# A change to a kernel

A Trainium2 kernel in raw Bass. Each change is traced through the code before it is run; then its result is given, and at the end why.

## The inputs

From the reference program:

~~~python
D_MODEL = 1024
BATCH = 1
SEQ = 512
DEPTH = 2
CHUNK = 64
EPS = 1e-6
HEAD_DIM = 64
H_A = D_MODEL // (2 * HEAD_DIM)
A_PREV_CHUNKS = 8
MAX_REL_DIST = 256
H_B = D_MODEL // (2 * HEAD_DIM)
H_B_KV = H_B // 4
B_WINDOW = 128
B_PREV_CHUNKS = B_WINDOW // CHUNK
ATTN_PROJ = 3 * H_A * HEAD_DIM + H_B * HEAD_DIM + 2 * H_B_KV * HEAD_DIM
D_INNER = 2 * D_MODEL
SSM_HEAD_DIM = 64
SSM_HEADS = D_INNER // SSM_HEAD_DIM
SSM_GROUPS = 4
SSM_STATE = 128
SSM_CONV = 4
SSD_CHUNK = 64
SSM_CONV_CH = D_INNER + 2 * SSM_GROUPS * SSM_STATE
SSM_PROJ = D_INNER + SSM_CONV_CH + SSM_HEADS
D_FF = ((8 * D_MODEL // 3 + 127) // 128) * 128
FFN_CONV = 3
N_A_LAYERS = DEPTH // 2
N_B_LAYERS = DEPTH - N_A_LAYERS
CONV_WIDTH = 31
DIFF_HEADS = 8
DIFF_HEAD_DIM = 64
DIFF_V_DIM = 2 * DIFF_HEAD_DIM
ROT_DIM = DIFF_HEAD_DIM // 4
ROPE_THETA = 500000.0
Q_BLOCK = 128
MEM_TOKENS = 256
MEM_HEADS = 4
MEM_HEAD_DIM = D_MODEL // MEM_HEADS
FFN_HIDDEN = -(-(8 * D_MODEL) // (3 * 256)) * 256
def setup_inputs(seed=0):
    out = dict(first_inputs(seed))
    for name, value in second_inputs(seed + 1).items():
        if name != "x":
            out[name + "_2"] = value
    return out
def setup_inputs(seed=0):
    import zlib
    import numpy as np
    out = dict(_drawn_inputs(seed))
    spreads = {}
    factors = {'q_norm_a': 7.153,
     'k_norm_a': 7.672,
     'q_norm_b': 5.0,
     'k_norm_b': 4.255,
     'ffn_conv_b': 3.245,
     'norm_mix_2': 5.823,
     'norm_mem_2': 8.0,
     'norm_ffn_2': 4.509,
     'norm_final_2': 25.63,
     'conv_b_pw1_2': 8.0,
     'conv_b_dw_2': 4.812,
     'conv_ln_g_2': 4.957,
     'conv_ln_b_2': 8.0,
     'conv_b_pw2_2': 5.491,
     'kv_norm_2': 6.828,
     'diff_lambda_q1_2': 3.634,
     'diff_lambda_k1_2': 7.067,
     'diff_lambda_k2_2': 7.846,
     'diff_subln_g_2': 170.124,
     'sinks': 64.0}
    for name, (base, spread) in spreads.items():
        noise = np.random.default_rng([zlib.crc32(name.encode()), seed]).standard_normal(out[name].shape)
        drawn = base * np.exp(spread * noise) if base else spread * noise
        out[name] = __import__('jax').numpy.asarray(drawn.astype(out[name].dtype))
    for name, factor in factors.items():
        out[name] = (out[name] * factor).astype(out[name].dtype)
    return out
~~~

## The kernel

This version passes the check below. Parts that the changes do not touch are left out, as marked.

~~~python
import math
from contextlib import ExitStack
import numpy as np
import concourse.bass as bass
from concourse import mybir
F32 = mybir.dt.float32
F32R = mybir.dt.float32r
BF16 = mybir.dt.bfloat16
I32 = mybir.dt.int32
ALU = mybir.AluOpType
ACT = mybir.ActivationFunctionType
AX_X = mybir.AxisListType.X
ds = bass.ds
P = 128
# ... lines 15 to 17 left out
NT = S // P
# ... lines 19 to 25 left out
M = 256
CONVW = 31
# ... lines 28 to 34 left out
PROBS = 4
# ... lines 36 to 98 left out
class Unit:
    def __init__(self, scores, nk, scale, sink=None, rel=None):
        self.scores, self.nk, self.scale, self.sink, self.rel = scores, nk, scale, sink, rel
# ... lines 102 to 109 left out
def build(nc, A, out, stages=ALL):
# ... lines 111 to 113 left out
    with ExitStack() as ctx:
# ... lines 115 to 134 left out
        ident = sb("ident", [P, P])
# ... lines 136 to 156 left out
        a_prob_t = sb("a_prob_t", [P, PROBS, S])
        a_pt_t = sb("a_pt_t", [P, 2, S])
        a_stat = sb("a_stat", [P, 5, 64])
        v_tmp = a_prob_t[:, 0:2, :]
        q_root_t = a_prob_t[:, 2:4, :]
# ... lines 162 to 172 left out
        rel_dram = nc.dram_tensor("rel_table", [8, 767], F32)
# ... lines 174 to 194 left out
        o_diag = a_pt_t
# ... lines 196 to 207 left out
        c_s = a_pt_t
# ... lines 209 to 230 left out
        bank = [ctx.enter_context(nc.psum_tensor(f"bank{i}", [P, 512], F32)) for i in range(8)]
        NORM_BANK = bank[7]
# ... lines 233 to 252 left out
        a_score, a_max, a_exp, a_prob, a_turn, a_pt, a_pv, a_oh, a_ol = (
            sem(n) for n in ("a_score", "a_max", "a_exp", "a_prob", "a_turn", "a_pt", "a_pv", "a_oh", "a_ol"))
# ... lines 255 to 258 left out
        def score_bank(n, peers):
            return bank[((0, 1, 2, 7) if peers == 1 else (0, 1, 2, 4))[n % 4]]
        def turned_bank(k, peers):
            return bank[3 + k % 2 if peers == 1 else 3]
        def attn_units():
            units, turns, groups = [], [], []
            for pair in range(8):
                first = len(units)
                for half in range(2):
                    lo, hi = 64 * half, 64 * half + 64
                    for t in range(NT):
                        if pair < 4:
                            h, kc, nk, k0 = 2 * pair + half, 4 + pair, P * (t + 1), 0
                            vcol = h * 64
                            bias = [(flip[:], rel[:, h % 4, 512 - P * t:640], 0, nk),
                                    (ident_b[:], masks_b[:, 0, :], nk - P, P)]
                        else:
                            h, kc = 4 * half + pair - 4, 12
                            nk, k0 = (P, 0) if t == 0 else (2 * P, P * (t - 1))
                            vcol = 512 + 64 * half
                            bias = [(ident_b[:], alibi_b[:, h, 256 - nk:256], 0, nk)]
                        qc = pair if pair < 4 else 8 + pair - 4
                        scores = [(qk[lo:hi, qc, t * P:(t + 1) * P], qk[lo:hi, kc, k0:k0 + nk], 0, nk)] + bias
                        u = Unit(scores, nk, 0.125, None if pair < 4 else sink_c[:, h:h + 1],
                                 h if pair < 4 else None)
                        u.pv = [(v_tok[:, k0 // P + kt, vcol:vcol + 64], kt, pair, lo, hi, t)
                                for kt in range(nk // P)]
                        units.append(u)
                groups.append((first, len(units), [pair]))
            return units, groups
        UNITS = {"attn": attn_units()}
        def mem_units():
            units, groups = [], []
            for h in range(KD // 2):
                first = len(units)
                for t in range(NT):
                    scores = [(m_q[:, 2 * h + k, t * P:(t + 1) * P], m_k[:, 2 * h + k, :], 0, M) for k in range(2)]
                    u = Unit(scores, M, 0.0625)
                    u.pv = [(m_v[:, kt, (2 * h + d) * P:(2 * h + d + 1) * P], kt, 2 * h + d, 0, P, t)
                            for d in range(2) for kt in range(M // P)]
                    units.append(u)
                groups.append((first, len(units), [2 * h, 2 * h + 1]))
            return units, groups
        UNITS["mem"] = mem_units()
        def diff_units():
            units, groups = [], []
            for h in range(KD):
                first = len(units)
                for t in range(NT):
                    nk = P * (t + 1)
                    for comp in range(2):
                        lo, hi = 64 * comp, 64 * comp + 64
                        u = Unit([(d_q[lo:hi, h, t * P:(t + 1) * P], d_k[lo:hi, h, 0:nk], 0, nk),
                                  (ident_b[:], masks_b[:, 1, :], nk - P, P)], nk, 0.125)
                        u.pv = [(d_v[:, kt, h * P:(h + 1) * P], kt, h, 0, P, t) for kt in range(t + 1)]
                        units.append(u)
                groups.append((first, len(units), [h]))
            return units, groups
# ... lines 317 to 343 left out
        def _(sp):
            def load_stream(st):
                w = A["w_" + st.name]
                def turn(i, chunks):
                    for j in range(chunks):
                        k = 0
                        for t, nb in enumerate(st.slabs):
                            o = j * st.per + t
                            slot = (st.slab0 + o) % SLOTS
                            sp.wait_ge(w_split, st.slab0 + o + 1 + i * 4 * st.per)
                            src = w[ds(4 * i + j, 1), :, k * P:(k + nb) * P] if not isinstance(i, int) \
                                else w[4 * i + j:4 * i + j + 1, :, k * P:(k + nb) * P]
                            sp.dma_start(w_raw[:, slot, 0:nb * P], src.rearrange("a p n -> (a p) n")) \
                                .then_inc(w_landed[slot], 16)
                            k += nb
                turns = st.chunks // 4
                with sp.Fori(0, turns) as i:
                    turn(i, 4)
                if st.chunks % 4:
                    turn(turns, st.chunks % 4)
# ... lines 364 to 366 left out
        def _(pool):
            pool.memset(ident[:], 0.0).then_inc(init_done, 1)
# ... lines 369 to 372 left out
            pool.affine_select(out=ident[:], in_=ident[:], compare_op=ALU.not_equal, fill=1.0, base=0,
# ... lines 374 to 379 left out
            def split_stream(st, first=None):
                def turn(i, chunks, between=None):
                    for j in range(chunks):
                        for t, nb in enumerate(st.slabs):
                            o = j * st.per + t
                            if between is not None and o == SLOTS:
                                between()
                            s = st.slab0 + o
                            slot = s % SLOTS
                            n = slice(0, nb * P)
                            pool.wait_ge(w_half, s + 1 + i * 4 * st.per)
                            pool.tensor_tensor(w_lo[:, slot, n], w_raw[:, slot, n], w_hi[:, slot, n].bitcast(F32),
                                               ALU.subtract).then_inc(w_split, 1)
                turns = st.chunks // 4
                if first is not None:
                    turn(0, 4, first)
                    if 4 * st.per <= SLOTS:
                        first()
                with pool.Fori(0 if first is None else 1, turns) as i:
                    turn(i, 4)
                if st.chunks % 4:
                    turn(turns, st.chunks % 4)
            def memory_lower(l):
                def do():
                    pool.wait_ge(m_half, kv_round(l))
                    pool.tensor_tensor(m_lo[:], m_in[:], m_hi[:].bitcast(F32), ALU.subtract).then_inc(m_split, 1)
                return do
            def by_head(t, g, n):
                return t[:, 0:n, 8 * g:8 * g + 8].unsqueeze(3).broadcast_to([P, n, 8, 64])
            def ssm_weights():
                pool.wait_ge(s_tokd, 2)
                for g in range(NGRP):
                    x = s_xt[:, g % 2, :, :].rearrange("p a (h d) -> p a h d", d=64)
                    xw = s_st[:, g % 2].rearrange("p a (h d) -> p a h d", d=64)
                    pool.wait_ge(s_copied, 5 * g + 4)
                    if g >= 2:
                        pool.wait_ge(s_y, 8 * (g - 1))
                    pool.tensor_tensor(xw, x[:, 0:NT - 1], by_head(s_tok[:, 2], g, NT - 1), ALU.mult).then_inc(s_xw_d, 1)
                    pool.wait_ge(s_xw_d, g + 1)
                    pool.tensor_tensor(x, x, by_head(s_tok[:, 0], g, NT), ALU.mult).then_inc(s_xd_d, 1)
            for st in ST.values():
                split_stream(st, {"ssm_out": ssm_weights, "mem_kv0": memory_lower(0),
                                  "mem_kv1": memory_lower(1)}.get(st.name))
        @block.tensor
        def _(pe):
            nrm = [0]
            xs = [0]
            fs = [0]
            def gemm(st, hi, lo, n, ready, after=None, peel=0, tail=0, start=0, stop=None, after_i=None):
                def chunk(c, j, i):
                    b = bank[(st.chunk0 + j) % BANKS][:, 0:n]
                    pe.wait_ge(bank_free, st.chunk0 + c + 1)
                    k = 0
                    for t, nb in enumerate(st.slabs):
                        slot = (st.slab0 + j * st.per + t) % SLOTS
                        pe.wait_ge(w_split, SLOTS + st.slab0 + c * st.per + t + 1)
                        for q in range(nb):
                            if j == 0:
                                ready(k)
                            wh = w_hi[:, slot, q * P:(q + 1) * P]
                            wl = w_lo[:, slot, q * P:(q + 1) * P]
                            last = k == st.kc - 1
                            pe.matmul(b, wh, hi[:, k, 0:n], start=(k == 0), stop=False)
                            pe.matmul(b, wh, lo[:, k, 0:n], start=False, stop=False)
                            mm = pe.matmul(b, wl, hi[:, k, 0:n], start=False, stop=last)
                            k += 1
                        mm.then_inc(w_used, 1)
                    if after is not None:
                        after(c, j)
                    if after_i is not None:
                        after_i(c, j, i)
                each(pe, stop or st.chunks, chunk, peel, tail, start)
            def v_turn(src, v, new, n, bnk):
                pe.wait_ge(bank_free, new)
                pe.wait_ge(v_ready, v + 1)
                for t in range(n // P):
                    mm = pe.transpose(bnk[:, t * P:(t + 1) * P], src[:, t * P:(t + 1) * P], ident[:])
                mm.then_inc(v_turned, 1)
            def attention(units, groups, peers=1, out=None):
                U = len(units)
                u0, t0, g0 = au[0], at[0], ag[0]
                group_of = {first: g for g, (first, _, _) in enumerate(groups)}
# ... lines 462 to 472 stand in the diff
                            l, r, c0, w = u.scores[k]
                            last = k == len(u.scores) - 1
                            mm = pe.matmul(score_bank(n, peers)[:, c0:c0 + w], l, r, start=(k == 0), stop=last,
                                           skip_group_check=True)
# ... lines 477 to 516 stand in the diff
            def attn():
                st = ST["attn_in"]
                def fin(c):
                    if isinstance(c, int) and c >= 13:
                        v_turn(v_tmp[:, c % 2, :], c - 13, BANKS + st.chunk0 + c + 1, S, bank[5 + c % 2])
                        return
                    pe.wait_ge(q_sq, c + 1)
                    if not isinstance(c, int) or c >= 2:
                        pe.wait_ge(q_root, c - 1)
                    pe.matmul(bank[5 + jj[0] % 2][:], head_ones[:], sq[:, jj[0] % 2, :], start=True, stop=True)\
                        .then_inc(q_sum, 1)
                jj = [0]
                def after(c, j):
                    first_sum(c, j)
                    if isinstance(c, int) and c == 0:
                        pe.wait_ge(cst_ready, 4)
                    if j >= 1:
                        jj[0] = j - 1
                        fin(c - 1)
                    if j == 3 or (isinstance(c, int) and c == 17):
                        jj[0] = j
                        fin(c)
                gemm(st, xh, xl, S, x_ready(KD * nrm[0]), after, peel=4, tail=6)
                pe.wait_ge(q_ready, 13)
                pe.wait_ge(flip_done, 2)
                pe.wait_ge(v_ready, 2 + 5)
                vt[0] = 5
                attention(*UNITS["attn"])
                gemm(ST["attn_out"], oh, ol, S, lambda k: pe.wait_ge(a_ol, k + 1))
            vt, au, at, ag, ap = [0], [0], [0], [0], [0]
            rc = [0]
            def mem_kv(l, after=None):
                kv = ST[f"mem_kv{l}"]
                v0 = vt[0]
                def fin(c, j):
                    v_turn(v_tmp[:, j % 2, 0:M], v0 + c - KD, BANKS + kv.chunk0 + c + 1, M, bank[5 + j % 2])
                pe.wait_ge(m_split, kv_round(l))
                gemm(kv, m_hi, m_lo, M, lambda k: None, after, peel=KD, stop=KD)
                gemm(kv, m_hi, m_lo, M, lambda k: None, lagged(fin, 15), start=KD)
                vt[0] += KD
            def mem(l):
                gemm(ST[f"mem_q{l}"], xh, xl, S, x_ready(KD * nrm[0]), first_sum, peel=4)
                pe.wait_ge(bank_free, BANKS + ST[f"mem_q{l}"].chunk0 + KD)
                pe.wait_ge(v_ready, 2 + vt[0])
                g0 = ag[0]
                attention(*UNITS["mem"])
                gemm(ST[f"mem_out{l}"], oh, ol, S, lambda k: pe.wait_ge(a_ol, g0 + k + 1))
            def diff():
                kv, q = ST["diff_kv"], ST["diff_q"]
                def turn_rope(st, src, r0):
                    def fin(c, j):
                        pe.wait_ge(bank_free, BANKS + st.chunk0 + c + 1)
                        pe.wait_ge(r_done, r0 + c + 1)
                        if r0:
                            pe.wait_ge(v_ready, 2 + vt[0])
                        pe.matmul(bank[5 + j % 2][:], rot[:], src[:, c, :] if isinstance(c, int) else
                                  src[:, ds(c, 1), :].rearrange("p a n -> p (a n)"), start=True, stop=True)\
                            .then_inc(r_rot, 1)
                    return fin
                v0 = vt[0]
                def fin_v(c, j):
                    v_turn(v_tmp[:, j % 2, :], v0 + c - KD, BANKS + kv.chunk0 + c + 1, S, bank[5 + j % 2])
                def after(c, j):
                    first_sum(c, j)
                    if isinstance(c, int) and c == 0:
                        pe.wait_ge(tab_done, 1)
                    lagged(turn_rope(kv, d_k, 0), 7)(c, j)
                gemm(kv, xh, xl, S, x_ready(KD * nrm[0]), after, peel=4, stop=KD)
                gemm(kv, xh, xl, S, lambda k: None, lagged(fin_v, 15), start=KD)
                vt[0] += KD
                gemm(q, xh, xl, S, lambda k: pe.wait_ge(y_lo, k + 1), lagged(turn_rope(q, d_q, KD), 7))
                pe.wait_ge(r_done, 2 + 2 * KD)
                pe.wait_ge(v_ready, 2 + vt[0])
                g0 = ag[0]
                def out(g):
                    pe.wait_ge(o_sq, g + 1)
                    for t in range(NT):
                        mm = pe.matmul(NORM_BANK[:, NT * g + t:NT * g + t + 1], sq[:, g % 2, t * P:(t + 1) * P],
                                       ones[:, 0:1], start=True, stop=True, skip_group_check=True)
                    mm.then_inc(o_sum, 1)
# ... lines 597 to 602 left out
                attention(*UNITS["diff"], peers=2, out=out)
                mem_kv(1, spread)
                gemm(ST["diff_out"], oh, ol, S, lambda k: pe.wait_ge(a_ol, g0 + k + 1))
            def conf():
                st = ST["pw1"]
                def conv(p, q):
# ... lines 609 to 611 left out
                    for n in range(CPE):
                        mm = pe.matmul(bank[5 + q][:], c_diag[:, q, n, :], c_u[:, q, n:n + S],
                                       start=(n == 0), stop=(n == CPE - 1))
                    mm.then_inc(c_pe, 1)
# ... lines 616 to 635 left out
            def ssm():
                st = ST["ssm_in"]
                acs_of = lambda c: slice(c * P, (c + 1) * P)
                def after(c, j):
                    first_sum(c, j)
                    if isinstance(c, int) and c == 3:
                        pe.wait_ge(s_v, 1)
                        for n, src in enumerate((s_dt[:, 0, :], s_acs, s_dt[:, 1, :])):
                            for t in range(NT):
                                pe.transpose(bank[4][:, (NT * n + t) * SSMH:(NT * n + t + 1) * SSMH], src[:, acs_of(t)],
                                             ident[0:32, 0:32])
# ... lines 647 to 650 left out
                def prepare(g, r):
                    if r < 4:
# ... lines 653 to 658 left out
                        for t in range(NT):
                            mm = pe.transpose(b[:, acs_of(t)], s_xbc[:, 8 + 4 * g + r, acs_of(t)], ident[:])
                        mm.then_inc(s_turn, 1)
# ... lines 662 to 664 left out
                    for t in range(NT):
                        mm = pe.matmul(bank[4][:, acs_of(t)], s_xbc[:, g, acs_of(t)], s_xbc[:, 4 + g, acs_of(t)],
                                       start=True, stop=True, skip_group_check=True)
                    mm.then_inc(s_cbp, 1)
                    pe.wait_ge(s_copied, 5 * g + 3)
                    for t in range(NT):
                        mm = pe.transpose(bank[5][:, acs_of(t)], s_xbc[:, g, acs_of(t)], ident[:])
                    mm.then_inc(s_turn, 1)
                def inflow(g):
# ... lines 674 to 676 left out
                    for t in range(NT - 1):
                        mm = pe.matmul(bank[4 + t][:], s_xbc[:, g, acs_of(t)], s_st[:, g % 2, t, :], start=True, stop=True)
                    mm.then_inc(s_u, 1)
# ... lines 680 to 686 left out
                for n in range(SSMH + 7):
# ... lines 688 to 700 left out
                    if 0 <= k < SSMH:
                        g, f = k // 8, k // 2
                        lo = 64 * (k % 2)
                        y = bank[2 + f % 2][lo:lo + 64, :]
# ... lines 705 to 712 left out
                        for t in range(NT):
                            mm = pe.matmul(y[:, acs_of(t)], s_xt[:, g % 2, t, h], s_dk[:, k % 3, acs_of(t)],
                                           start=True, stop=(t == 0), skip_group_check=True)
                            if t:
                                mm = pe.matmul(y[:, acs_of(t)], s_st[:, g % 2, t - 1, h], s_ea[:, k % 3, acs_of(t)],
                                               start=False, stop=True, skip_group_check=True)
                        mm.then_inc(s_y, 1)
# ... lines 720 to 765 left out
        def _(dve):
            nrm = [0]
            steps = [0]
# ... lines 769 to 787 left out
            def residual(st, gain, bias=None):
                zero_acc()
                k0 = KD * nrm[0]
                def chunk(c, j, i):
                    b = bank[(st.chunk0 + j) % BANKS]
                    dve.wait_ge(w_used, SLOTS + st.slab0 + (c + 1) * st.per)
                    if bias is None:
# ... lines 795 to 801 left out
            def step(ins):
                ins.then_inc(dve_step, 1)
                steps[0] += 1
                dve.wait_ge(dve_step, steps[0])
            def attention(units, groups, peers=1, out=None, lam=None):
                U = len(units)
                u0, t0, g0 = au[0], at[0], ag[0]
                ends = {last: (g, chunks) for g, (_, last, chunks) in enumerate(groups)}
                nch = len(groups[0][2])
                for s_ in range(U + 6):
                    for lag, do in out or ():
                        if s_ - lag in ends:
                            do(ends[s_ - lag][0])
                    if s_ < U:
                        u, cs = units[s_], slice(s_, s_ + 1)
                        dve.wait_ge(a_score, u0 + s_ + 1)
                        step(dve.reduce_max(a_stat[:, 0, cs], score_bank(s_, peers)[:, 0:u.nk], AX_X))
                        if u.sink is None:
# ... lines 820 to 826 left out
                    r = s_ - 1
                    if 0 <= r < U:
                        u, cs = units[r], slice(r, r + 1)
                        dve.wait_ge(a_exp, u0 + r + 1)
                        if u.sink is not None:
                            step(dve.tensor_tensor(a_stat[:, 2, cs], a_stat[:, 2, cs], a_stat[:, 3, cs], ALU.add))
                        step(dve.reciprocal(a_stat[:, 4, cs], a_stat[:, 2, cs]))
                        pr = a_prob_t[:, r % PROBS, 0:u.nk]
                        if peers == 1:
                            dve.tensor_scalar(pr, pr, a_stat[:, 4, cs], None, ALU.mult).then_inc(a_prob, 1)
                        elif r % 2 == 0:
                            step(dve.tensor_scalar(pr, pr, a_stat[:, 4, cs], None, ALU.mult))
                        else:
                            step(dve.tensor_scalar(a_stat[:, 4, cs], a_stat[:, 4, cs], lam, None, ALU.mult))
                            first = a_prob_t[:, (r - 1) % PROBS, 0:u.nk]
                            dve.scalar_tensor_tensor(first, pr, a_stat[:, 4, cs], first, ALU.mult, ALU.add)\
                                .then_inc(a_prob, 1)
                    if s_ - 4 in ends and out is None:
                        g, chunks = ends[s_ - 4]
                        for n, ch in enumerate(chunks):
                            dve.wait_ge(a_oh, g0 + g * nch + n + 1)
                            dve.tensor_tensor(ol[:, ch, :], bank[5 + ch % 2][:], oh[:, ch, :].bitcast(F32),
                                              ALU.subtract).then_inc(a_ol, 1)
                au[0] += U
                at[0] += U // peers
                ag[0] += len(groups) * nch
# ... lines 853 to 895 left out
            c_rope = a_prob_t[:, 2, :]
            def diff(s):
# ... lines 898 to 939 left out
                def raw(g):
                    dve.wait_ge(a_pv, a_pv0 + NT * (g + 1))
                    dve.tensor_copy(d_q[:, g, :], bank[5 + g % 2][:]).then_inc(o_raw, 1)
                def diagonal(g):
# ... lines 944 to 946 left out
                    dve.tensor_tensor(o_diag[:, g % 2, :].rearrange("p (a n) -> p a n", n=P),
                                      ident[:].unsqueeze(1).broadcast_to([P, NT, P]), r, ALU.mult).then_inc(o_dia, 1)
# ... lines 949 to 957 left out
                attention(*UNITS["diff"], peers=2, lam=lam_e[:, 3:4], out=((5, raw),))
# ... lines 959 to 974 left out
            def ssm(s):
# ... lines 976 to 978 left out
                def softplus_and_sums():
# ... lines 980 to 1002 left out
                    dve.tensor_tensor(t(2)[:, 0:P].rearrange("p (a n) -> p a n", a=NT),
                                      ident[0:32, 0:32].unsqueeze(1).broadcast_to([32, NT, 32]),
# ... lines 1005 to 1105 left out
            def conf(s):
# ... lines 1107 to 1123 left out
                with dve.Fori(0, KD // 2) as i:
# ... lines 1125 to 1130 left out
                    for n in range(nst):
                        for q in range(2):
                            p, tap = 2 * i + q, CPE + n
                            w, src, y = col("dw_w", CONVW * p + tap), c_u[:, q, tap:tap + S], row(c_y, p)
                            if n == 0:
                                dve.tensor_scalar(y, src, w, col("dw_b", p), ALU.mult, ALU.add).then_inc(c_step, 1)
                            else:
                                dve.wait_ge(c_step, k0 + 2 * n + q - 1)
                                dve.scalar_tensor_tensor(y, src, w, y, ALU.mult, ALU.add).then_inc(c_step, 1)
# ... lines 1140 to 1217 left out
            def ffn(si, so, s, conv):
                norm_recip()
                st = ST[si]
                if conv:
                    dve.memset(f_g[:, 0:2], 0.0).then_inc(dve_step, 1)
                    steps[0] += 1
                    dve.wait_ge(dve_step, steps[0])
# ... lines 1225 to 1267 left out
            dve.tensor_copy(ident_b[:], ident[:]).then_inc(cst_ready, 1)
# ... lines 1269 to 1277 left out
                dve.tensor_copy(alibi_b[:], cst[:, 4 * P:].rearrange("p (a n) -> p a n", a=8)).then_inc(cst_ready, 1)
                dve.wait_ge(cst_ready, 4)
            nconv = 0
            for s in stages:
                if s == "attn":
                    attn(s)
                elif s.startswith("mem"):
                    mem(int(s[3]), s)
                elif s == "diff":
                    diff(s)
                elif s == "conf":
                    conf(s)
                elif s == "ssm":
                    ssm(s)
                elif s.startswith("ffn"):
                    ffn("ffn_in" + s[3], "ffn_out" + s[3], s, ("ffn_w" + s[3], "ffn_b" + s[3], None, nconv))
                    nconv += 1
                elif s.startswith("glu"):
                    ffn("glu_in" + s[3], "glu_out" + s[3], s, None)
                elif s == "final":
                    norm_recip()
                    for c in range(KD):
                        dve.scalar_tensor_tensor(xt[:, c, :], xt[:, c, :], col("norm_final", c), rstd[:],
                                                 ALU.mult, ALU.mult).then_inc(out_ready, 1)
        @block.scalar
        def _(act):
            nrm = [0]
            ffns = [0]
            nconv = [0]
            def xt_(c):
                return xt[:, ds(c, 1), :].rearrange("p a n -> p (a n)")
            def xh_(c):
                return xh[:, ds(c, 1), :].rearrange("p a n -> p (a n)")
            def prepare_x(ready, k0, gain):
                def chunk(c, j, i):
                    ready(c)
                    act.wait_ge(x_acc, k0 + c - 1) if (not isinstance(c, int) or k0 + c > 1) else None
                    act.activation(sq[:, j % 2, :], xt_(c), ACT.Square).then_inc(x_sq, 1)
                    act.activation(xh_(c), xt_(c), ACT.Copy, scale=col(gain, c)).then_inc(x_hi, 1)
                return chunk
            def half(s, slot, rounds):
                act.wait_ge(w_landed[slot], 16 * rounds)
                act.wait_ge(w_used, s + 1)
                act.activation(w_hi[:, slot, :], w_raw[:, slot, :], ACT.Copy).then_inc(w_half, 1)
            def next_half(st, j, i):
                for t in range(st.per):
                    o = st.slab0 + j * st.per + t + SLOTS
                    if isinstance(i, int) and o + 4 * st.per * i >= SLABS:
                        continue
                    half(o + 4 * st.per * i, o % SLOTS, o // SLOTS + 1 + i * st.per)
            def residual(st, gain):
                k0 = KD * nrm[0]
                def chunk(c, j, i):
                    act.wait_ge(bank_free, BANKS + st.chunk0 + c + 1)
                    next_half(st, j, i)
                    body(c, j, i)
                body = prepare_x(lambda c: None, k0, gain)
                each(act, KD, chunk, peel=KD if st.slab0 + st.chunks * st.per == SLABS else 0)
            def norm_root(k=None):
                nrm[0] += 1
                act.wait_ge(nrm_sum, nrm[0])
                act.activation(root, NORM_BANK[:], ACT.Sqrt, scale=1.0 / D, bias=eps[:, 0:1]).then_inc(nrm_root, 1)
            def attention(units, groups, peers=1, out=None, oh_lag=4):
                U = len(units)
                u0, t0, g0 = au[0], at[0], ag[0]
                ends = {last: (g, chunks) for g, (_, last, chunks) in enumerate(groups)}
                nch = len(groups[0][2])
                for s_ in range(U + 6):
                    for lag, do in out or ():
                        if s_ - lag in ends:
                            do(ends[s_ - lag][0])
                    if s_ < U:
                        u, cs = units[s_], slice(s_, s_ + 1)
                        act.wait_ge(a_max, u0 + s_ + 1)
                        if s_ >= PROBS:
                            act.wait_ge(a_turn, t0 + (s_ - PROBS) // peers + 1)
                        if u.sink is not None:
                            act.activation(a_stat[:, 3, cs], u.sink, ACT.Exp, bias=a_stat[:, 1, cs]).then_inc(a_aux, 1)
                        act.activation(a_prob_t[:, s_ % PROBS, 0:u.nk], score_bank(s_, peers)[:, 0:u.nk], ACT.Exp,
                                       bias=a_stat[:, 1, cs], scale=u.scale, accum_out=a_stat[:, 2, cs])\
# ... lines 1358 to 1364 stand in the diff
                            act.wait_ge(a_pv, t0 + k - 1)
                        act.activation(a_pt_t[:, k % 2, 0:u.nk], turned_bank(k, peers)[:, 0:u.nk], ACT.Copy)\
                            .then_inc(a_pt, 1)
                    if s_ - 4 in ends and out is None:
                        g, chunks = ends[s_ - 4]
                        last = groups[g][1]
                        act.wait_ge(a_pv, t0 + last // peers)
                        for ch in chunks:
                            act.activation(oh[:, ch, :], bank[5 + ch % 2][:], ACT.Copy).then_inc(a_oh, 1)
                au[0] += U
                at[0] += U // peers
                ag[0] += len(groups) * nch
            au, at, ag = [0], [0], [0]
            a_aux = sem("a_aux")
            vt = [0]
            def row(t, c):
                return t[:, c, :] if isinstance(c, int) else t[:, ds(c, 1), :].rearrange("p a n -> p (a n)")
            def value(dst, v, vc, j, n):
                act.wait_ge(v_turned, v + 1)
                act.activation(dst[:, :, ds(vc * P, P)], bank[5 + j % 2][:, 0:n].rearrange("p (a n) -> p a n", n=P),
                               ACT.Copy).then_inc(v_ready, 1)
            def mem_kv(l, before):
                kv = ST[f"mem_kv{l}"]
                v0 = vt[0]
                vt[0] += KD
                act.wait_ge(w_used, SLOTS + before)
                act.dma_start(m_in[:], A["memt"]).then_inc(m_landed, 16)
                act.wait_ge(m_landed, 16 * kv_round(l))
                act.activation(m_hi[:], m_in[:], ACT.Copy).then_inc(m_half, 1)
                def chunk(c):
                    next_half(kv, c % 4, c // 4)
                    if c > KD:
                        value(m_v, v0 + c - KD - 1, c - KD - 1, (c - 1) % 4, M)
                    if c == 2 * KD - 1:
                        value(m_v, v0 + KD - 1, KD - 1, c % 4, M)
                return chunk
            def mem(l, s):
                q = ST[f"mem_q{l}"]
                norm_root()
                each(act, KD, lambda c, j, i: next_half(q, j, i))
                attention(*UNITS["mem"])
                residual(ST[f"mem_out{l}"], GAIN[nxt[s]])
            def diff(s):
                kv, q = ST["diff_kv"], ST["diff_q"]
                ang, turns = d_t[:, 0, :], d_t[:, 1, :]
                act.dma_start(pos_i, A["pos"].broadcast_to([P, S])).then_inc(tab_in, 16)
                act.dma_start(freq[:], A["freq"]).then_inc(tab_in, 16)
                act.dma_start(rot[:], A["rot"]).then_inc(tab_in, 16)
                act.dma_start(d_q[:, 0, 0:256], A["lam"].broadcast_to([P, 256])).then_inc(lam_in, 16)
                act.wait_ge(tab_red, 1)
                act.activation(sine[:], ang, ACT.Sin).then_inc(tab_sin, 1)
                act.activation(turns, ang, ACT.Sin, scale=0.5).then_inc(tab_sin, 1)
                act.wait_ge(lam_sum, 1)
                act.activation(lam_e[:, 2:4], lam_e[:, 0:2], ACT.Exp).then_inc(lam_exp, 1)
                v0 = vt[0]
                def key(c, j, i):
                    next_half(kv, j, i)
                    if isinstance(c, int) and c == 0:
                        norm_root()
                each(act, KD, key, peel=4)
                def chunk(c, j, i):
                    next_half(kv, j, i)
                    lagged(lambda c, j: value(d_v, v0 + c - KD, c - KD, j, S), 15)(c, j)
                each(act, 2 * KD, chunk, start=KD)
                vt[0] += KD
                act.wait_ge(w_used, SLOTS + kv.slab0 + 2 * KD)
                for c in range(KD):
                    act.activation(xh[:, c, :], xt[:, c, :], ACT.Copy, scale=col("norm_mix2_1", c)).then_inc(y_hi, 1)
                each(act, KD, lambda c, j, i: next_half(q, j, i))
                chunk = mem_kv(1, q.slab0 + KD)
                def square(g):
                    act.wait_ge(o_raw, g + 1)
                    act.activation(sq[:, g % 2, :], d_q[:, g, :], ACT.Square).then_inc(o_sq, 1)
                def upper(g):
                    act.wait_ge(o_new, g + 1)
                    act.activation(oh[:, g, :], d_q[:, g, :], ACT.Copy, scale=1.0 - LAMBDA_INIT)\
                        .then_inc(a_oh, 1)
                attention(*UNITS["diff"], peers=2, out=((5, square),))
                act.wait_ge(o_sum, KD)
                act.activation(o_r[:], NORM_BANK[:, 0:NT * KD], ACT.Sqrt, scale=1.0 / P, bias=eps[:, 1:2]).then_inc(o_root, 1)
# ... lines 1445 to 1449 left out
            def ssm(s):
# ... lines 1451 to 1455 left out
                def taps(c, j, i):
                    act.wait_ge(bank_free, BANKS + st.chunk0 + c + 1)
                    next_half(st, j, i)
                    if isinstance(c, int) and c == 0:
# ... lines 1460 to 1467 left out
                        act.activation(s_one[:], ident[0:32, 0:32], ACT.Copy).then_inc(s_split, 1)
# ... lines 1469 to 1535 left out
            def conf(s):
                st = ST["pw1"]
                norm_root()
                def diag(p, q):
                    act.wait_ge(c_pe, p + 1)
                    for n in range(CPE):
                        act.activation(c_diag[:, q, n, :], ident[:], ACT.Copy,
                                       scale=col("dw_w", CONVW * p + n)).then_inc(c_dia, 1)
                def turn(i):
                    for j in range(4):
                        next_half(st, j, i)
                    for q in range(2):
                        p = 2 * i + q
                        act.wait_ge(bank_free, BANKS + st.chunk0 + 2 * p + 2)
                        act.activation(c_g[:, q, :], c_g[:, q, :], ACT.Sigmoid, bias=col("pw1_b", 2 * p + 1))\
                            .then_inc(c_sig, 1)
                    for q in range(2):
                        diag(2 * i + q, q)
                turn(0)
                with act.Fori(1, KD // 2) as i:
                    turn(i)
# ... lines 1557 to 1581 left out
            def load_rel(h, after):
                if after is not None:
                    act.wait_ge(a_score, after)
                src = bass.AP(rel_dram, h * 767, [[1, P], [1, 640]])
                act.dma_start(rel[:, h % 4, :], src).then_inc(rel_buf[h % 4], 16)
# ... lines 1587 to 1685 left out
def fcol(v):
    return np.ascontiguousarray(np.asarray(v).reshape(-1, P).T)
# ... lines 1688 to 1714 left out
def layout(I):
# ... lines 1716 to 1723 left out
    A["xt"] = np.ascontiguousarray(np.asarray(I["x"])[0].T).reshape(KD, P, S)
    A["memt"] = np.ascontiguousarray(np.asarray(I["mem_2"])[0].T.reshape(KD, P, M).transpose(1, 0, 2))
# ... lines 1726 to 1757 left out
    pair = lambda v: np.concatenate([v, v])[:, None]
    c["g_qk"] = np.concatenate([pair(I["q_norm_a"][0])] * 4 + [pair(I["k_norm_a"][0])] * 4
                               + [pair(I["q_norm_b"][0])] * 4 + [pair(I["k_norm_b"][0])], 1)
# ... lines 1761 to 1780 left out
def kernel(**inputs):
# ... lines 1782 to 1790 left out
    return np.ascontiguousarray(result.results[0]["out"].reshape(D, S).T)[None]
~~~

## The check

Each version is built for the chip and then run in the instruction-level simulator with its race detector on. The run must end, and the outputs must be finite and agree with the reference within bounds. A version can fail by a data race, a semaphore race, a deadlock, NaN or inf, wrong values, a read of memory that it has not written, or a refusal by the build. The simulator fills memory that was never written with NaN and refuses most reads of bytes that still belong to an earlier tile.

## Change 1, to the kernel above

~~~diff
--- before.py
+++ after.py
@@ -462,11 +462,11 @@
                 nch = len(groups[0][2])
                 ends = {last: g for g, (_, last, _) in enumerate(groups)}
                 def score(m):
-                    pair = (2 * m, 2 * m + 1)
-                    if m >= 2:
-                        pe.wait_ge(a_exp, u0 + 2 * m - 2)
-                    for k in range(len(units[pair[0]].scores)):
-                        for n in pair:
+                    tiles = range(peers * m, peers * (m + 1))
+                    if tiles[-1] >= 4:
+                        pe.wait_ge(a_exp, u0 + tiles[-1] - 3)
+                    for k in range(len(units[tiles[0]].scores)):
+                        for n in tiles:
                             u = units[n]
                             if u.rel is not None and n % NT == 0 and k == 1:
                                 pe.wait_ge(rel_buf[u.rel % 4], 16 * (u.rel // 4 + 1))
@@ -477,40 +477,39 @@
                             if last:
                                 mm.then_inc(a_score, 1)
                 def turn(m):
-                    for r in ((2 * m, 2 * m + 1) if peers == 1 else (2 * m + 1,)):
-                        k = r // peers
-                        src = a_prob_t[:, (r - peers + 1) % PROBS, :]
-                        pe.wait_ge(a_prob, t0 + k + 1)
-                        if k >= 3 - peers:
-                            pe.wait_ge(a_pt, t0 + k - 2 + peers)
-                        for kt in range(units[r].nk // P):
-                            mm = pe.transpose(turned_bank(k, peers)[:, kt * P:(kt + 1) * P],
-                                              src[:, kt * P:(kt + 1) * P], ident[:])
-                        mm.then_inc(a_turn, 1)
+                    u = units[peers * (m + 1) - 1]
+                    src = a_prob_t[:, peers * m % PROBS, :]
+                    pe.wait_ge(a_prob, t0 + m + 1)
+                    if m >= 3 - peers:
+                        pe.wait_ge(a_pt, t0 + m - 2 + peers)
+                    for kt in range(u.nk // P):
+                        mm = pe.transpose(turned_bank(m, peers)[:, kt * P:(kt + 1) * P], src[:, kt * P:(kt + 1) * P],
+                                          ident[:])
+                    mm.then_inc(a_turn, 1)
                 def outputs(m):
-                    rs = (2 * m, 2 * m + 1) if peers == 1 else (2 * m + 1,)
-                    if 2 * m in group_of:
-                        held = group_of[2 * m] * nch + nch - 2
+                    u = units[peers * (m + 1) - 1]
+                    if peers * m in group_of:
+                        held = group_of[peers * m] * nch + nch - 2
                         if held > 0:
                             pe.wait_ge(a_ol, g0 + held) if out is None else pe.wait_ge(o_raw, held)
-                    pe.wait_ge(a_pt, t0 + rs[-1] // peers + 1)
-                    steps = [(r, x) for r in rs for x in units[r].pv]
-                    for r, (v, kt, ch, lo, hi, t) in steps:
-                        nk = units[r].nk // P
+                    pe.wait_ge(a_pt, t0 + m + 1)
+                    nk = u.nk // P
+                    for v, kt, ch, lo, hi, t in u.pv:
                         mm = pe.matmul(bank[5 + ch % 2][lo:hi, t * P:(t + 1) * P], v,
-                                       a_pt_t[:, r // peers % 2, kt * P:(kt + 1) * P], start=(kt == 0),
+                                       a_pt_t[:, m % 2, kt * P:(kt + 1) * P], start=(kt == 0),
                                        stop=(kt == nk - 1), skip_group_check=True)
-                        if (kt, ch) == (units[r].pv[-1][1], units[r].pv[-1][2]):
-                            mm.then_inc(a_pv, 1)
-                for m in range(U // 2 + (2 if out is None else 4)):
-                    if m < U // 2:
+                    mm.then_inc(a_pv, 1)
+                T = U // peers
+                turn_lag, out_lag = (3, 4) if peers == 1 else (1, 2)
+                for m in range(T + out_lag + (0 if out is None else 2)):
+                    if m < T:
                         score(m)
-                    if out is not None and 2 * m - 6 in ends:
-                        out(ends[2 * m - 6])
-                    if 0 <= m - 2 < U // 2:
-                        outputs(m - 2)
-                    if 0 <= m - 1 < U // 2:
-                        turn(m - 1)
+                    if out is not None and peers * m - 6 in ends:
+                        out(ends[peers * m - 6])
+                    if 0 <= m - out_lag < T:
+                        outputs(m - out_lag)
+                    if 0 <= m - turn_lag < T:
+                        turn(m - turn_lag)
                 au[0] += U
                 at[0] += U // peers
                 ag[0] += len(groups) * nch
@@ -1358,7 +1357,8 @@
                             .then_inc(a_exp, 1)
                         if u.rel is not None and s_ % NT == NT - 1 and u.rel + 4 < 8:
                             load_rel(u.rel + 4, u0 + s_ + 1)
-                    for r in (() if s_ % 2 == 0 or not 0 <= s_ - 2 < U else (s_ - 3, s_ - 2) if peers == 1 else (s_ - 2,)):
+                    r = s_ - (3 if peers == 1 else 2)
+                    if 0 <= r < U and (r + 1) % peers == 0:
                         u, k = units[r], r // peers
                         act.wait_ge(a_turn, t0 + k + 1)
                         if k >= 2:
~~~

### Trace

1. The hunks, in order.
- PE `score`: the fixed pair becomes `tiles = range(peers * m, peers * (m + 1))`. It touches score banks 0, 1, 2, 7 (peers 1) or 0, 1, 2, 4 (peers 2) and the `a_exp` wait.
- PE `turn`: one turn per m. It touches `a_prob_t` slots, banks 3 and 4, `a_prob`, `a_pt`, `a_turn`.
- PE `outputs`: one PV group per m. It touches banks 5 and 6, `a_pt_t[:, m % 2]`, the `held` wait on `a_ol` or `o_raw`, and `a_pv`.
- PE loop: `T = U // peers`, lags (3, 4) for peers 1 and (1, 2) for peers 2. Each trip runs score, then out, then outputs, then turn.
- ACT: two copies on odd `s_` become one copy of `r = s_ - 3` per trip (peers 1). Peers 2 keeps `s_ - 2`, filtered to odd r.

2. `score`, peers 1. Unit n uses bank index n % 4. At n = 4 the wait is `a_exp >= u0 + 1`, so exp of unit 0 has left bank 0. At n = 5 it is u0 + 2, and at n = 31 it is u0 + 28, unit 27 being the previous user of that bank. Exp itself waits on `a_max`, so the DVE read is earlier too. For peers 2, m = 2 gives tiles 4, 5 and a wait of u0 + 2, the same as the old 2m - 2. Closed by `pe.wait_ge(a_exp, u0 + tiles[-1] - 3)`.

3. Does issuing one tile's matmuls back to back harm the accumulation? In half 1 of the "attn" stage, k = 0 uses rows 64 to 127 and the bias matmul uses all 128 rows, into the same bank. The Trainium skill says matmuls start and complete in program order and warns of different row tiles running concurrently in one bank. A full-row matmul shares array rows 64 to 127 with its predecessor, so they are not disjoint row tiles. Only the first matmul has `start=(k == 0)`, so no second clear hits the bank. No fault is shown here.

4. `turn`, peers 1. Turn m reads slot m % 4 after `a_prob >= t0 + m + 1`, and writes bank 3 + m % 2. For m >= 2 it waits `a_pt >= t0 + m - 1`, meaning copy m - 2 is done and the bank is free. Slot reuse: exp `s_` waits `a_turn >= t0 + s_ - 3`, which is turn `s_ - 4`. Memory order holds. Peers 2: source slot 2m % 4 equals the old (r - 1) % 4 with r = 2m + 1, and `a_pt >= t0 + m` for m >= 1 is the old wait. Unchanged in effect.

5. `outputs` and the ACT copy, peers 1. Output m waits `a_pt >= t0 + m + 1` and reads slot m % 2. Copy k with k >= 2 waits `a_pv >= t0 + k - 1`, which is output k - 2, the slot's last reader. One `a_pv` per unit is issued on the last matmul, as the counts expect: 32 in "attn", 16 in "mem". In `mem_units` pv holds two chunks of two kt each, and the final matmul comes last in both. No data race appears.

6. Can the three engines always progress in the "attn" stage? A middle trip, `s_` = 10:
- PE trip 10 scores unit 10 (exp 6 needed), runs outputs(6) (copy 6, made at ACT trip 9), then turn(7) (prob 7, made at DVE trip 8; copy 5, made at ACT trip 8).
- ACT trip 10 does exp 10 (turn 6, from PE trip 9) and copy 7 (turn 7, from PE trip 10; output 5, from PE trip 9).

At a group boundary nch = 1, so held = g - 1. Group 1 starts at unit 8 with held = 0 and no wait. Group 2 starts at unit 16 and its outputs(16), PE trip 20, wait for one `a_ol`, that of group 0, which ACT supplies at `s_` = 12. There is slack of a whole group, so this stage runs on. The tail also fits: output 31 is at m = 35, the last of 36 trips, and ACT's last drain is at `s_` = 36 of 38 trips.

7. The "mem" stage has groups of NT = 4 units and nch = 2, so held is tighter: `held = group_of[peers * m] * nch + nch - 2`. For the group starting at unit 4 this is 1 * 2 + 2 - 2 = 2. Output 4 therefore needs both `a_ol` increments of the immediately preceding group, as it should, since each group fills banks 5 and 6. Does the producer of those increments get there?

DVE issues `a_ol` only after `dve.wait_ge(a_oh, g0 + g * nch + n + 1)`. ACT issues that `a_oh` under `if s_ - 4 in ends`; ends has key 4 for group 0, so at `s_` = 8. In trip 8 ACT's order is exp 8, then the new copy block with `r = 5`, then the `oh` copies.

The copy block's first line is `act.wait_ge(a_turn, t0 + k + 1)`, that is `a_turn >= t0 + 6`, which only turn(5) supplies.

8. Where is turn(5) on the PE queue? `turn(m - turn_lag)` with lag 3 puts it in trip m = 8. `outputs(m - out_lag)` with lag 4 puts outputs(4) in the same trip, and outputs is called before turn. The PE order in trip 8 is score(8), outputs(4), turn(5).

The cycle is:
- PE stands at outputs(4) on `pe.wait_ge(a_ol, g0 + 2)`.
- DVE in trip 8 stands on `a_oh >= g0 + 1`.
- ACT in trip 8 stands on `a_turn >= t0 + 6`, before its `oh` copies.
- turn(5) is behind outputs(4) on PE.

9. Could something break the cycle?
- The `a_turn` count before turn(5) is turns 0 to 4, so t0 + 5, one short.
- `a_ol` has no other printed increment that would count here; g0 is `ag[0]`, the running chunk count (8 after "attn"), on each engine.
- A PE wait ahead of a matmul holds its instruction stream; the skill's pull-ahead covers LDWEIGHTS only, not the later transpose past a wait.
- ACT is strict FIFO, so the `oh` copies cannot pass the waiting copy.

Why did the old order escape? Old PE trip 3 ran turn for units 4 and 5, and outputs(4) came in trip 4. Old ACT did copies 4 and 5 at `s_` = 7 and none at `s_` = 8, so `oh` was reached with turn(5) already issued. The new lags make turn(5) follow outputs(4).

10. Peers 2 in "diff": T = U // 2, the loop has T + 4 trips as before, outputs lag 2 and turn lag 1, and ACT takes odd r = `s_ - 2`, so every count equals the old. `o_raw` comes from DVE through `out`, untouched. No new fault there.

11. The contents of `ALL` are left out, but the dispatch and both memory KV streams are printed, and "mem" is a stage of it in any reading. Banks, slots and counts are sound, and "attn" should complete. In the first "mem" attention, PE, DVE and ACT each wait on the next at unit 4, on every schedule. The forecast is a deadlock.

Verdict before the run: it deadlocks (chance of passing: 3 in 100).

### Result

The version deadlocked.

~~~text
DeadlockException: Deadlock detected!
simulate(): machine quiescent with 18 timeline(s) still parked — deadlock:
  core 0 I-14135: parked on SemWait { wait: SyncWait { sync_type: semaphore, id: 154, ant_name: Some("a_oh"), wait_mode: sem_ge_imm, wait_value: Some(17), wait_reg: None }, receive_overhead_ns: 7 }
  core 0 I-19102: parked on SemWait { wait: SyncWait { sync_type: semaphore, id: 151, ant_name: Some("a_turn"), wait_mode: sem_ge_imm, wait_value: Some(70), wait_reg: None }, receive_overhead_ns: 4 }
  core 0 I-1944: parked on SemWait { wait: SyncWait { sync_type: semaphore, id: 105, ant_name: Some("w_half"), wait_mode: sem_ge_reg, wait_value: None, wait_reg: Some("Pool_tmp_1941") }, receive_overhead_ns: 35 }
[cut]
~~~

## Trying a fix

Step 8 found this cycle. `a_turn` 70 is t0 + 6 with t0 = 64, the count from turn(5). `a_oh` 17 is g0 + 1 if g0 is 16, likely eight more from a left-out stage. PE's own entry is cut. The repair must issue turn(5) before outputs(4).

~~~diff
--- before.py
+++ after.py
@@ -507,8 +507,8 @@
                     if out is not None and peers * m - 6 in ends:
                         out(ends[peers * m - 6])
+                    if 0 <= m - turn_lag < T:
+                        turn(m - turn_lag)
                     if 0 <= m - out_lag < T:
                         outputs(m - out_lag)
-                    if 0 <= m - turn_lag < T:
-                        turn(m - turn_lag)
                 au[0] += U
                 at[0] += U // peers
~~~

In trip 8, turn(5) needs only prob 5 and copy 3, so ACT passes copy 5 (output 3 came in trip 7), makes the `oh` copies, and DVE frees outputs(4). The order also changes in "diff": turn(m - 1) needs copy m - 2, which needs output m - 4 of an earlier trip, so no cycle forms there. Counts and slots stay. The remaining risk is a fault in later stages that the deadlock hid. Chance of passing: 90 in 100.

The patched version passed the check.

The pass confirms that the patched order completes; it was not run on a chip. The patch cures the fault: `turn` no longer stands behind the `a_ol` wait. It keeps the change's single-tile trips and its lags, and also swaps the calls for peers 2, where the fault did not need it. The try's "must" is too strong: moving ACT's `oh` block ahead of its copy block would also break this cycle, though that is untested. The g0 of 16 rests partly on left-out lines.

## Why change 1 failed

The rule comes from the code: on in-order queues, waits that form a cycle never clear, whatever the timing, so an item that another engine needs before it can satisfy a wait must stand ahead of that wait. Before the change, the pairing put both turns of units 4 and 5 in the trip before `outputs(4)`. The Trainium skill's page on debugging hangs lists unsatisfiable semaphore waits among the usual causes, so a chip should hang too (not run).

The trace in hindsight. The forecast was right, by the real cause; steps 7 and 8 decided it.

"attn" has 8 pairs × 2 halves × 4 tiles = 64 units, so step 5's "32 in "attn"" should be 64. Step 6's "output 31 is at m = 35, the last of 36 trips" should be output 63, at m = 67, the last of 68; its "`s_` = 36 of 38 trips" should be 68 of 70. Step 6 also has ACT supply the `a_ol` of group 0 at `s_` = 12: ACT supplies `a_oh` there, and DVE issues `a_ol` after it. In step 7 the `a_turn` wait is the copy block's first wait, not its first line. None of these touches the cycle.

Step 11 guessed at `ALL`; the message shows that "mem" was reached. The patched version passed, so no second fault lay behind the deadlock in this check.

To carry over. When software-pipeline lags or call order change on any queue, find for each group boundary which later item the consumer engine needs before it frees the group, and check that the producer issues it ahead of its own wait. Repeat this for every stage with its own group length and chunk count, since "attn" survived where "mem" did not.
